# A change to a kernel

A Trainium2 kernel in Tile for eight cores. Each change is traced through the code before it is run; then its result is given, and at the end why.

## The inputs

From the reference program:

~~~python
D_MODEL = 1024
BATCH = 1
SEQ = 256
DEPTH = 2
N_A = DEPTH // 2
N_B = DEPTH - N_A
N_HEADS = 8
HEAD_DIM = D_MODEL // (2 * N_HEADS)
V_DIM = 2 * HEAD_DIM
CONV_WIDTH = 3
N_GROUPS = 4
EXPERTS_PER_GROUP = 4
N_EXPERTS = N_GROUPS * EXPERTS_PER_GROUP
TOP_K = 2
D_EXPERT = D_MODEL // 2
Q_BLOCK = 128
EPS = 1e-6
NEG_INF = -1e30
kernel_name = "yoco_shortconv_diffattn_hmoe_adaln"
_drawn_inputs = setup_float32
def setup_float32(seed: int = 0) -> dict:
    key = jax.random.key(0)
    ks = iter(jax.random.split(key, 40))
    D = D_MODEL
    f32 = jnp.float32
    def nrm(shape, s):
        return jax.random.normal(next(ks), shape, f32) * s
    return {
        "x": nrm((BATCH, SEQ, D), 1.0),
        "c": nrm((BATCH, D), 1.0),
        "mod_w": nrm((DEPTH, D, 6 * D), 0.5 * D ** -0.5),
        "mod_b": nrm((DEPTH, 6 * D), 0.02),
        "norm_mix_g": 1.0 + nrm((DEPTH, D), 0.02),
        "norm_ffn_g": 1.0 + nrm((DEPTH, D), 0.02),
        "conv_in_w": nrm((N_A, D, 3 * D), D ** -0.5),
        "conv_w": nrm((N_A, CONV_WIDTH, D), CONV_WIDTH ** -0.5),
        "conv_b": nrm((N_A, D), 0.02),
        "conv_out_w": nrm((N_A, D, D), D ** -0.5),
        "kv_mod_w": nrm((D, 2 * D), 0.5 * D ** -0.5),
        "kv_mod_b": nrm((2 * D,), 0.02),
        "kv_norm_g": 1.0 + nrm((D,), 0.02),
        "kv_w": nrm((D, 2 * D), D ** -0.5),
        "q_w": nrm((N_B, D, D), D ** -0.5),
        "lam_q1": nrm((N_B, HEAD_DIM), 0.1),
        "lam_k1": nrm((N_B, HEAD_DIM), 0.1),
        "lam_q2": nrm((N_B, HEAD_DIM), 0.1),
        "lam_k2": nrm((N_B, HEAD_DIM), 0.1),
        "subln_g": 1.0 + nrm((N_B, V_DIM), 0.02),
        "o_w": nrm((N_B, D, D), D ** -0.5),
        "router_group_w": nrm((DEPTH, D, N_GROUPS), D ** -0.5),
        "router_group_b": nrm((DEPTH, N_GROUPS), 0.01),
        "router_exp_w": nrm((DEPTH, D, N_EXPERTS), D ** -0.5),
        "router_exp_b": nrm((DEPTH, N_EXPERTS), 0.01),
        "exp_w1": nrm((DEPTH, N_EXPERTS, D, D_EXPERT), D ** -0.5),
        "exp_w3": nrm((DEPTH, N_EXPERTS, D, D_EXPERT), D ** -0.5),
        "exp_w2": nrm((DEPTH, N_EXPERTS, D_EXPERT, D), D_EXPERT ** -0.5),
        "final_norm_g": 1.0 + nrm((D,), 0.02),
    }
def setup_float32(seed=0):
    import zlib
    import numpy as np
    out = dict(_drawn_inputs(seed))
    spreads = {}
    factors = {'norm_mix_g': 3.212,
     'norm_ffn_g': 3.769,
     'conv_b': 6.073,
     'kv_mod_b': 5.704,
     'kv_norm_g': 8.0,
     'lam_q1': 4.506,
     'lam_k1': 5.762,
     'lam_q2': 4.751,
     'lam_k2': 8.0,
     'subln_g': 7.807,
     'router_group_b': 6.49,
     'router_exp_b': 7.587,
     'final_norm_g': 2.743}
    for name, (base, spread) in spreads.items():
        noise = np.random.default_rng([zlib.crc32(name.encode()), seed]).standard_normal(out[name].shape)
        drawn = base * np.exp(spread * noise) if base else spread * noise
        out[name] = __import__('jax').numpy.asarray(drawn.astype(out[name].dtype))
    for name, factor in factors.items():
        out[name] = (out[name] * factor).astype(out[name].dtype)
    return out
def setup_inputs():
    return {k: jnp.asarray(v).astype(jnp.bfloat16) for k, v in setup_float32(0).items()}
~~~

## The kernel

This version passes the check below. Parts that the changes do not touch are left out, as marked.

~~~python
import math
from concourse import mybir
import concourse.bass as bass
ALL = ("core_a", "core_b", "hbm")
G = [list(range(8))]
BF = mybir.dt.bfloat16
F32 = mybir.dt.float32
F16 = mybir.dt.float16
ALU = mybir.AluOpType
AF = mybir.ActivationFunctionType
AX = mybir.AxisListType
EPS = 1e-6
LAMBDA_INIT = 0.8 - 0.6 * math.exp(-0.3)
CAP = 64
LIM = CAP
YS = 16.0
def input_shard_spec():
    return {
        "kv_mod_w": (None, ALL),
        "kv_mod_b": (ALL,),
        "conv_w": (None, None, ALL),
        "conv_b": (None, ALL),
        "conv_out_w": (None, None, ALL),
        "q_w": (None, None, ALL),
        "o_w": (None, None, ALL),
        "router_group_w": (None, ALL, None),
        "router_exp_w": (None, ALL, None),
    }
def kernel(tc, ins, outs):
    nc = tc.nc
    V, S, P, T = nc.vector, nc.scalar, nc.gpsimd, nc.tensor
    import contextlib
    with contextlib.ExitStack() as st:
        wp = st.enter_context(tc.sbuf_pool(name="wp", bufs=1))
        sb = st.enter_context(tc.sbuf_pool(name="sb", bufs=1))
        ps = st.enter_context(tc.psum_pool(name="ps", bufs=1))
        st.enter_context(tc.manual_schedule())
        def sbt(shape, dt, name, tag=None):
            return sb.tile(shape, dt, name=name, tag=tag or name)
        def p1(shape, dt=F32):
            return ps.tile(shape, dt, name="b1", tag="b1", bufs=8)
        x_sb = wp.tile([128, 2, 1024], BF, name="x_sb")
        c_sb = wp.tile([128, 8], BF, name="c_sb")
        parA = wp.tile([36, 128], BF, name="parA")
        parB = wp.tile([17, 128], BF, name="parB")
        mbr = wp.tile([1, 1792], BF, name="mbr")
        lam4 = wp.tile([4, 64], BF, name="lam4")
        modwa = [wp.tile([128, 8, 256], BF, name=f"modwa{l}", tag="modwa") for l in range(2)]
        modwb = [wp.tile([128, 8, 512], BF, name=f"modwb{l}", tag="modwb") for l in range(2)]
        kvmw = wp.tile([128, 8, 256], BF, name="kvmw")
        ciw = wp.tile([128, 8, 3, 128], BF, name="ciw")
        cow = wp.tile([128, 8, 128], BF, name="cow")
        w1 = [[wp.tile([128, 8, 512], BF, name=f"w1_{l}{e}") for e in range(2)] for l in range(2)]
        w3 = [[wp.tile([128, 8, 512], BF, name=f"w3_{l}{e}") for e in range(2)] for l in range(2)]
        w2 = [[wp.tile([128, 4, 1024], BF, name=f"w2_{l}{e}") for e in range(2)] for l in range(2)]
        qw = wp.tile([128, 8, 128], BF, name="qw")
        kvw = wp.tile([128, 8, 2, 128], BF, name="kvw")
        ow = wp.tile([128, 8, 128], BF, name="ow")
        nc.sync.dma_start(out=c_sb[:], in_=ins["c"][0, :].rearrange("(p k) -> p k", p=128))
        xv = ins["x"][0].rearrange("(t p) d -> p t d", p=128)
        for t in range(2):
            (S if t else nc.sync).dma_start(out=x_sb[:, t, :], in_=xv[:, t, :])
        mhalf = sbt([128, 2], F32, "mhalf")
        V.memset(mhalf[:], -0.5)
        act0 = sbt([128, 2], F32, "act0")
        S.activation(act0[:], mhalf[:], AF.Tanh, scale=0.5)
        pid = nc.partition_id()
        LAG = 3
        bulk = []
        gate = [None]
        def dep(ins_, on):
            tc.add_manual_dep(ins_.ins, on.ins.name, mybir.DependencyInfo(mybir.DependencyClass.Sync, mybir.DependencyReason.DATA), reason="load order")
        def load(out, in_):
            d = nc.sync.dma_start(out=out, in_=in_)
            if len(bulk) >= LAG:
                dep(d, bulk[-LAG])
            if gate[0] is not None:
                dep(d, gate[0])
                gate[0] = None
            bulk.append(d)
        def small(out, in_):
            nc.sync.dma_start(out=out, in_=in_)
        def rows(ap):
            return ap.rearrange("(k p) n -> p k n", p=128)
        def expert(n, l, e):
            return ins[n][l, bass.ds(e, 1)].rearrange("o k n -> (o k) n")
        def load_moda(l):
            load(modwa[l][:], ins["mod_w"][l, :, bass.ds(pid * 256, 256)].rearrange("(p k) n -> p k n", p=128))
        def load_modb(l):
            m = ins["mod_w"][l, :, bass.ds(pid * 512 + 2048, 512)].rearrange("(p k) n -> p k n", p=128)
            for h in range(2):
                load(modwb[l][:, h * 4 : (h + 1) * 4, :], m[:, h * 4 : (h + 1) * 4, :])
        def load_ciw(i, k0=0, k1=8):
            load(ciw[:, k0:k1, i, :], rows(ins["conv_in_w"][0, :, bass.ds(pid * 128 + 1024 * i, 128)])[:, k0:k1, :])
        def load_kv(i):
            load(kvw[:, :, i, :], rows(ins["kv_w"][:, bass.ds(pid * 128 + 1024 * i, 128)]))
        def load_up(l, e, pieces=range(4)):
            for i in pieces:
                t, n, h = ((w1, "exp_w1"), (w3, "exp_w3"))[i // 2] + (i % 2,)
                load(t[l][e][:, h * 4 : (h + 1) * 4, :], rows(expert(n, l, pid * 2 + e))[:, h * 4 : (h + 1) * 4, :])
        def load_down(l, e, pieces=range(2)):
            for h in pieces:
                load(w2[l][e][:, h * 2 : (h + 1) * 2, :], rows(expert("exp_w2", l, pid * 2 + e))[:, h * 2 : (h + 1) * 2, :])
        def behind(ins_):
            gate[0] = ins_
        load_moda(0)
        load_ciw(1)
        load_ciw(2, 0, 4)
        S.dma_start(out=mbr[:, 0:256], in_=ins["mod_b"][0:1, bass.ds(pid * 256, 256)])
        S.dma_start(out=parA[0:16, :], in_=ins["norm_mix_g"].rearrange("l (j p) -> (l j) p", p=128))
        R_NM, R_CW, R_CB, R_NF = 0, 16, 19, 20
        ones_f = sbt([128, 128], F32, "ones_f")
        V.memset(ones_f[:], 1.0)
        ones_b = sbt([128, 128], BF, "ones_b")
        V.memset(ones_b[:], 1.0)
        one2 = sbt([1, 2], BF, "one2")
        V.memset(one2[:], 0.0)
        V.memset(one2[:, 0:1], 1.0)
        mone = sbt([128, 2], F32, "mone")
        V.memset(mone[:], -1.0)
        slopes = sbt([128, 8], F32, "slopes")
        for h in range(8):
            V.memset(slopes[:, h : h + 1], 2.0 ** -(h + 1))
        z = sbt([128, 258], F32, "z")
        V.memset(z[:, 0:2], 0.0)
        lalls = []
        for l in range(2):
            lall = sbt([128, 9, 62], F32, f"lall{l}")
            V.memset(lall[:, 8, :], 0.0)
            V.memset(lall[:, 8, 20:21], EPS)
            V.memset(lall[:, 8, 41:42], EPS)
            lalls.append(lall)
        salls = []
        for l in range(2):
            s_ = sbt([128, 9, 2], F32, f"sall{l}")
            V.memset(s_[:, 8, :], EPS)
            salls.append(s_)
        id_f = sbt([128, 128], F32, "id_f")
        P.affine_select(out=id_f[:], in_=ones_f[:], pattern=[[-1, 128]], compare_op=ALU.is_equal, fill=0.0, base=0, channel_multiplier=1)
        tri_f = sbt([128, 128], F32, "tri_f")
        P.affine_select(out=tri_f[:], in_=ones_f[:], pattern=[[1, 128]], compare_op=ALU.is_ge, fill=0.0, base=0, channel_multiplier=-1)
        iota_i = sbt([128, CAP], mybir.dt.int32, "iota_i")
        P.iota(iota_i[:], pattern=[[1, CAP]], base=1, channel_multiplier=0)
        di = []
        for qt in range(2):
            n = 128 * (qt + 1)
            d_ = sbt([128, n], mybir.dt.int32, f"di{qt}", tag=("zc", "cg")[qt])
            P.iota(d_[:], pattern=[[1, n]], base=-128 * qt, channel_multiplier=-1)
            di.append(d_)
        P.dma_start(out=parA[16:19, :], in_=ins["conv_w"][0])
        P.dma_start(out=parA[19:20, :], in_=ins["conv_b"][:, :])
        P.dma_start(out=parA[20:36, :], in_=ins["norm_ffn_g"].rearrange("l (j p) -> (l j) p", p=128))
        rw = wp.tile([128, 2, 20], BF, name="rw")
        rb = wp.tile([128, 2, 20], BF, name="rb")
        id_b = sbt([128, 128], BF, "id_b")
        V.tensor_copy(id_b[:], id_f[:])
        id_h = sbt([128, 128], F16, "id_h")
        V.tensor_copy(id_h[:], id_f[:])
        tri_b = sbt([128, 128], BF, "tri_b")
        V.tensor_copy(tri_b[:], tri_f[:])
        iota_b = sbt([128, CAP], BF, "iota_b")
        V.tensor_copy(iota_b[:], iota_i[:])
        xsq = sbt([128, 2, 1024], BF, "xsq", tag="g1")
        xss = sbt([128, 2], F32, "xss")
        ct = sbt([128, 8], F32, "ct")
        S.activation(ct[:], c_sb[:], AF.Tanh, scale=0.5)
        S.activation(xsq[:, 0, :], x_sb[:, 0, :], AF.Square, accum_out=xss[:, 0:1])
        S.dma_start(out=mbr[:, 256:768], in_=ins["mod_b"][0:1, bass.ds(pid * 512 + 2048, 512)])
        ct2 = sbt([128, 8], F32, "ct2")
        V.tensor_scalar(ct2[:], ct[:], 0.5, 0.5, op0=ALU.mult, op1=ALU.add)
# ... lines 171 to 176 left out
        def gemv(out, parts):
            tiles = [(w, b0, j) for w, b0, n in parts for j in range(n)]
            for i, (w, b0, j) in enumerate(tiles):
                T.matmul(out[:, i, :], mbr[:, b0 + j * 128 : b0 + (j + 1) * 128], one2[:], start=i == 0, stop=False)
            for h in range(2):
                for i, (w, b0, j) in enumerate(tiles):
                    for k in range(4 * h, 4 * h + 4):
                        T.matmul(out[:, i, :], w[:, k, j * 128 : (j + 1) * 128], cact[:, k, :], start=False, stop=k == 7 and i == len(tiles) - 1)
        def gather(pairs, inside=None):
            with tc.collective(replica_groups=G, shared_outs=[o for o, _ in pairs], sems=len(pairs)) as cc:
                if inside:
                    inside()
                for (o, i), sem in zip(pairs, cc.sems):
                    inc = cc.remote_dma_broadcast_einops(o, i, remote_sem=sem, repeat="R p f -> S p R f")
                    assert inc == 16
                for (o, i), sem in zip(pairs, cc.sems):
                    cc.wait_inc(sem, 16, acquire=[o])
        def warm(n):
            if not n:
                return
            wt = p1([128, 128])
            for _ in range(n):
                T.matmul(wt[:], ones_b[:], ones_b[:], start=True, stop=True)
        warm(34)
        xms = sbt([128, 2], F32, "xms")
        V.tensor_scalar(xms[:], xss[:], 1.0 / 1024, EPS, op0=ALU.mult, op1=ALU.add)
        xr = sbt([128, 2], F32, "xr")
        mp0 = p1([128, 2, 2])
        gemv(mp0, [(modwa[0], 0, 2)])
        warm(5)
        xo = sbt([128, 2, 128], BF, "xo")
        V.tensor_copy(xo[:], x_sb[:, :, bass.ds(pid * 128, 128)])
        m0s = sbt([128, 2], F32, "m0s")
        i_m0 = V.tensor_reduce(m0s[:], mp0[:], axis=AX.X, op=ALU.add)
        m0 = sbt([128, 8, 2], F32, "m0")
        gather([(m0[:], m0s[:])], lambda: P.tensor_tensor(xr[:], xms[:], mhalf[:], op=ALU.pow))
        behind(i_m0)
        load_ciw(2, 4, 8)
        load_ciw(0)
        load_modb(0)
        small(rw[:, :, 0:4], ins["router_group_w"].rearrange("l p n -> p l n"))
        small(rw[:, :, 4:20], ins["router_exp_w"].rearrange("l p n -> p l n"))
        load(cow[:], rows(ins["conv_out_w"][0]))
        xd = sbt([128, 2, 128], F16, "xd")
        for t in range(2):
            V.tensor_scalar(xd[:, t, :], id_h[:], xr[:, t : t + 1], None, op0=ALU.mult)
        xtp = [p1([128, 2, 256]) for _ in range(4)]
        for q in range(4):
            for k in range(2):
                for t in range(2):
                    T.matmul(xtp[q][:, k, t * 128 : (t + 1) * 128], x_sb[:, t, (2 * q + k) * 128 : (2 * q + k + 1) * 128], xd[:, t, :], start=True, stop=True)
        pt = p1([128, 36], BF)
        T.transpose(pt[:], parA[:], id_b[0:36, 0:36])
        fm = sbt([128, 36], F32, "fm")
        V.tensor_copy(fm[:], pt[:])
        xop = p1([128, 256], BF)
        for t in range(2):
            T.transpose(xop[:, t * 128 : (t + 1) * 128], xo[:, t, :], id_b[:])
        m0f = m0[:].rearrange("p r j -> p (r j)").rearrange("p (v k) -> p v k", v=2)
        a0 = sbt([128, 8], F32, "a0")
        V.scalar_tensor_tensor(a0[:], m0f[:, 1, :], 1.0, fm[:, R_NM : R_NM + 8], op0=ALU.add, op1=ALU.mult)
        b0 = m0f[:, 0, :]
        warm(9)
        h0 = sbt([128, 8, 256], F16, "h0", tag="g3")
        for k in range(8):
            xk = xtp[k // 2][:, k % 2, :]
            if k in (2, 5, 7):
                S.activation(h0[:, k, :], xk, AF.Identity, bias=b0[:, k : k + 1], scale=a0[:, k : k + 1])
            else:
                V.tensor_scalar(h0[:, k, :], xk, a0[:, k : k + 1], b0[:, k : k + 1], op0=ALU.mult, op1=ALU.add)
        e16s = sbt([16, 8], BF, "e16s")
        V.tensor_add(e16s[:], id_b[0:16, 0:8], id_b[0:16, 8:16])
        e16 = sbt([16, 8, 128], BF, "e16")
        V.tensor_copy(e16[:], e16s[:].unsqueeze(2).broadcast_to([16, 8, 128]))
        slope = sbt([128, 1], F32, "slope")
        V.tensor_copy(slope[:], slopes[:, bass.ds(pid, 1)])
        alibi, dfs = [], []
        for qt in range(2):
            n = 128 * (qt + 1)
            df = sbt([128, n], F32, f"df{qt}", tag=("bv", "ex0")[qt])
            V.tensor_scalar(df[:], di[qt][:], slope[:], None, op0=ALU.mult)
            dfs.append(df)
        gown = sbt([128, 3], F32, "gown")
        for i, r in enumerate((R_NF, R_NF + 8)):
            V.tensor_copy(gown[:, i : i + 1], fm[:, bass.ds(pid + r, 1)])
        xT = sbt([128, 256], F32, "xT0", tag="x3T")
        V.tensor_copy(xT[:], xop[:])
        L1 = {}
        def late_params():
            ptb = p1([128, 17], BF)
            T.transpose(ptb[:], parB[:], id_b[0:17, 0:17])
            fmB = sbt([128, 17], F32, "fmB")
            V.tensor_copy(fmB[:], ptb[:])
            V.tensor_copy(gown[:, 2:3], fmB[:, bass.ds(pid + 9, 1)])
            gsub = sbt([128, 1], F32, "gsub")
            V.tensor_scalar(gsub[:], fmB[:, 8:9], 1.0 - LAMBDA_INIT, None, op0=ALU.mult)
            lp4 = p1([64, 4], BF)
            T.transpose(lp4[:], lam4[:], id_b[0:4, 0:4])
            lt4 = sbt([64, 4], F32, "lt4")
            V.tensor_copy(lt4[:], lp4[:])
            lt = sbt([64, 2], F32, "lt")
            V.tensor_mul(lt[:], lt4[:, 0:2], lt4[:, 2:4])
            lsp = p1([128, 2])
            T.matmul(lsp[:], ones_f[0:64, :], lt[:], start=True, stop=True)
            le = sbt([128, 2], F32, "le")
            S.activation(le[:], lsp[:], AF.Exp)
            neglam = sbt([128, 1], F32, "neglam")
            V.scalar_tensor_tensor(neglam[:], le[:, 1:2], -LAMBDA_INIT, le[:, 0:1], op0=ALU.add, op1=ALU.subtract)
            L1.update(gsub=gsub, fmB=fmB, neglam=neglam)
        up = [p1([128, 256]) for _ in range(3)]
        korder = range(8)
        for i in (1, 2, 0):
            for k in korder:
                T.matmul(up[i][:], ciw[:, k, i, :], h0[:, k, :], start=k == 0, stop=k == 7)
        cg = sbt([128, 256], F32, "cg")
        S.copy(cg[:], up[1][:])
        V.tensor_mul(z[:, 2:258], up[2][:], cg[:])
        zc = sbt([128, 256], F32, "zc")
        V.tensor_scalar(zc[:], z[:, 2:258], fm[:, R_CW + 2 : R_CW + 3], fm[:, R_CB : R_CB + 1], op0=ALU.mult, op1=ALU.add)
        V.scalar_tensor_tensor(zc[:], z[:, 1:257], fm[:, R_CW + 1 : R_CW + 2], zc[:], op0=ALU.mult, op1=ALU.add)
        V.scalar_tensor_tensor(zc[:], z[:, 0:256], fm[:, R_CW : R_CW + 1], zc[:], op0=ALU.mult, op1=ALU.add)
        ycf = sbt([128, 132], F32, "ycf")
        yc = ycf[:].bitcast(F16)
        mp0b = p1([128, 4, 2])
        gemv(mp0b, [(modwb[0], 256, 4)])
        i_yc = V.scalar_tensor_tensor(yc[:, 0:256], up[0][:], 1.0 / YS, zc[:], op0=ALU.mult, op1=ALU.mult)
        V.tensor_reduce(ycf[:, 128:132], mp0b[:], axis=AX.X, op=ALU.add)
        yaf = sbt([128, 8, 132], F32, "yaf", tag="g4")
        ya = yaf[:].bitcast(F16)
        gather([(yaf[:], ycf[:])])
        for qt, df in enumerate(dfs):
            n = 128 * (qt + 1)
            al = sbt([128, n], BF, f"al{qt}")
            P.affine_select(out=al[:], in_=df[:], pattern=[[-1, n]], compare_op=ALU.is_ge, fill=-1e30, base=128 * qt, channel_multiplier=1)
            alibi.append(al)
        behind(i_yc)
        load_up(0, 0, [0])
        small(rb[:, :, 0:4], ins["router_group_b"][:, :].partition_broadcast(128))
        small(rb[:, :, 4:20], ins["router_exp_b"][:, :].partition_broadcast(128))
        load_up(0, 0, [1, 2])
        warm(28)
        def own_columns(l, mb):
            own = sbt([128, 4], F32, f"own{l}")
            mc = sbt([128, 4, 8], F32, f"mc{l}")
            V.tensor_copy(mc[:].rearrange("p v k -> p (v k)").rearrange("p (r j) -> p r j", j=4), mb)
            V.tensor_copy(own[:], mc[:, :, bass.ds(pid, 1)].rearrange("p v o -> p (v o)"))
            L1[f"mc{l}"] = mc
            return own
        def ffn_params(l, own):
            arow = sbt([128, 1], F32, f"arow{l}")
            V.scalar_tensor_tensor(arow[:], own[:, 2:3], 1.0, gown[:, l : l + 1], op0=ALU.add, op1=ALU.mult)
            rws = sbt([128, 20], F32, f"rws{l}")
            V.tensor_scalar(rws[:], rw[:, l, :], arow[:], None, op0=ALU.mult)
            return arow, rws
        def ffn_shift(l, own):
            mc = L1[f"mc{l}"]
            def early():
                rf = rfs[l]
                cp = p1([128, 20])
                T.matmul(cp[:], own[:, 1:2].broadcast_to([128, 128]), rf[:], start=True, stop=True)
                lsb = sbt([128, 62], F32, f"lsb{l}")
                V.tensor_copy(lsb[:, 42:62], cp[:])
                return lsb
            def late(evac):
                bhl = sbt([128, 2, 8], BF, f"bhl{l}")
                V.tensor_copy(bhl[:, 0, :], mc[:, 1, :])
                V.tensor_sub(bhl[:, 1, :], mc[:, 1, :], bhl[:, 0, :])
                bp = p1([16, 128], BF)
                T.transpose(bp[:], bhl[:].rearrange("p a k -> p (a k)"), id_b[:])
                bT = sbt([16, 128], BF, f"bT{l}")
                evac()
                V.tensor_copy(bT[:], bp[:])
                return bT
            return early, late
        def project(allx, w):
            pp = p1([128, 256])
            for k in range(8):
                T.matmul(pp[:], w[:, k, :], allx[:, k, 0:256], start=k == 0, stop=k == 7)
            return pp
        def residual(pp, gate_ap, xold, name):
            xnew = sbt([128, 256], F32, name)
            V.scalar_tensor_tensor(xnew[:], pp[:], gate_ap, xold[:], op0=ALU.mult, op1=ALU.add)
            return xnew
        def overflow(l, xT, own, xall, pos, rstd, cwb):
            wu = w1[l][0], w3[l][0]
            wd = w2[l][0]
            pr = sbt([128, 2], F32, f"ov_pr{l}", tag="ov_pr")
            cwe = sbt([128, 2], F32, f"ov_cw{l}", tag="ov_cw")
            so = sbt([128, 2, CAP], F16, f"ov_so{l}", tag="ov_so")
            sx = sbt([128, 2, CAP], BF, f"ov_sx{l}", tag="ov_sx")
            tok = sbt([CAP, 8, 128], F16, f"ov_tok{l}", tag="m_hg")
            ho = sbt([128, 8, CAP], BF, f"ov_ho{l}", tag="zc")
            tho = sbt([CAP, 512], F32, f"ov_th{l}", tag="m_th")
            go = sbt([CAP, 512], F32, f"ov_go{l}", tag="m_gg")
            hido = sbt([CAP, 512], BF, f"ov_hid{l}", tag="cg")
            hidt = sbt([128, 4, CAP], BF, f"ov_hidt{l}", tag="m_sq")
            yo = sbt([CAP, 128], BF, f"ov_yo{l}", tag="ov_yo")
            sco = sbt([CAP, 256], BF, f"ov_sc{l}", tag="m_xa")
            shift = L1[f"mc{l}"][:, 1, :].unsqueeze(2).broadcast_to([128, 8, CAP])
            with tc.For_i(0, 16, 1) as e:
                for t_, n in ((wu[0], "exp_w1"), (wu[1], "exp_w3")):
                    nc.sync.dma_start(out=t_[:], in_=rows(expert(n, l, e)))
                nc.sync.dma_start(out=wd[:, :, 0:128], in_=rows(expert("exp_w2", l, e)[:, bass.ds(pid * 128, 128)]))
                V.tensor_scalar(pr[:], pos[:, :, bass.ds(e, 1)].rearrange("p t o -> p (t o)"), float(-LIM), None, op0=ALU.add)
                V.tensor_mul(cwe[:], cwb[:, :, bass.ds(e, 1)].rearrange("p t o -> p (t o)"), rstd[:])
                with tc.For_i(0, (256 - LIM + CAP - 1) // CAP, 1):
                    for t in range(2):
# ... lines 384 to 386 left out
                    for q in range(2):
# ... lines 388 to 390 left out
                        V.tensor_copy(tok[:, 4 * q : 4 * q + 4, :], tkp[:])
                    hpo = p1([128, 8, CAP], F16)
                    for k in range(8):
                        T.transpose(hpo[:, k, :], tok[:, k, :], id_h[0:CAP, 0:CAP])
                    V.tensor_tensor(ho[:], hpo[:], shift, op=ALU.add)
                    hpair = []
                    for w in wu:
                        h_ = p1([CAP, 512])
                        for k in range(8):
                            T.matmul(h_[:], ho[:, k, :], w[:, k, :], start=k == 0, stop=k == 7)
                        hpair.append(h_)
                    S.activation(tho[:], hpair[0][:], AF.Tanh, scale=0.5)
                    V.scalar_tensor_tensor(go[:], tho[:], 1.0, hpair[0][:], op0=ALU.add, op1=ALU.mult)
                    V.tensor_mul(hido[:], go[:], hpair[1][:])
                    htp = p1([128, 4, CAP], BF)
                    for j in range(4):
                        T.transpose(htp[:, j, :], hido[:, j * 128 : (j + 1) * 128], id_b[0:CAP, 0:CAP])
                    V.tensor_copy(hidt[:], htp[:])
                    yo_ = p1([CAP, 128])
# ... lines 410 to 413 left out
                    for t in range(2):
                        T.transpose(tpo[:, t * 128 : (t + 1) * 128], sx[:, t, :], id_b[:])
                    V.tensor_copy(sco[:], tpo[:])
                    opo = p1([128, 256])
                    T.matmul(opo[:], yo[:], sco[:], start=True, stop=True)
                    V.scalar_tensor_tensor(xT[:], opo[:], own[:, 3:4], xT[:], op0=ALU.mult, op1=ALU.add)
        def moe(l, xT, fp, x_loads, y_loads, before_a2a, after_a2a):
            own, arow, rws, shift_early, shift_late = fp
            sq = sbt([128, 256], BF, f"sq{l}", tag="m_sq")
            S.activation(sq[:], xT[:], AF.Square, scale=1.0 / 32)
            xa = sbt([128, 256], BF, f"xa{l}", tag="m_xa")
            V.tensor_scalar(xa[:], xT[:], arow[:], None, op0=ALU.mult)
            lsb = shift_early()
            lp = p1([128, 42])
            T.matmul(lp[:, 0:20], xT[:, 0:128], rws[:], start=True, stop=True)
            T.matmul(lp[:, 21:41], xT[:, 128:256], rws[:], start=True, stop=True)
            for t in range(2):
                T.matmul(lp[:, t * 21 + 20 : t * 21 + 21], sq[:, t * 128 : (t + 1) * 128], ones_b[:, 0:1], start=True, stop=True)
            xp = p1([128, 256], BF)
            for t in range(2):
                T.transpose(xp[:, t * 128 : (t + 1) * 128], xa[:, t * 128 : (t + 1) * 128], id_b[:])
            bT = shift_late(lambda: V.tensor_copy(lsb[:, 0:42], lp[:]))
            xb = sbt([128, 256], BF, f"xb{l}", tag="m_xb")
            i_xb = S.copy(xb[:], xp[:])
            lall = lalls[l]
            xall = sbt([128, 8, 256], BF, f"xall{l}", tag="g1")
            gather([(lall[:, 0:8, :], lsb[:]), (xall[:], xb[:])])
            behind(i_xb)
            x_loads()
            hp = [p1([128, 2, 128]) for _ in range(4)]
            for k in range(8):
                T.matmul(hp[k // 2][:, k % 2, :], bT[:], e16[:, k, :], start=k % 2 == 0, stop=False)
            warm(24)
            lg = sbt([128, 62], F32, f"lg{l}", tag="m_lg")
            V.tensor_reduce(lg[:], lall[:].rearrange("p r f -> p f r"), axis=AX.X, op=ALU.add)
            lv = lg[:, 0:42].rearrange("p (t f) -> p t f", t=2)
            rstd = sbt([128, 2], F32, f"rstd{l}", tag="m_rstd")
            P.tensor_tensor(rstd[:], lv[:, :, 20:21].rearrange("p t o -> p (t o)"), mhalf[:], op=ALU.pow)
            lo = sbt([128, 2, 20], F32, f"lo{l}", tag="m_lo")
            for t in range(2):
                V.scalar_tensor_tensor(lo[:, t, :], lv[:, t, 0:20], rstd[:, t : t + 1], lg[:, 42:62], op0=ALU.mult, op1=ALU.add)
            gmax = sbt([128, 2], F32, f"gmax{l}", tag="m_gmax")
            V.tensor_reduce(gmax[:], lo[:, :, 0:4], axis=AX.X, op=ALU.max)
            pen = sbt([128, 2, 4], F32, f"pen{l}", tag="m_pen")
            V.tensor_tensor(pen[:], lo[:, :, 0:4], gmax[:].unsqueeze(2).broadcast_to([128, 2, 4]), op=ALU.is_lt)
            em = sbt([128, 2, 16], F32, f"em{l}", tag="m_em")
            for t in range(2):
                V.scalar_tensor_tensor(
                    em[:, t, :].rearrange("p (g e) -> p g e", g=4),
                    pen[:, t, :].unsqueeze(2).broadcast_to([128, 4, 4]),
                    -1e30,
                    lo[:, t, 4:20].rearrange("p (g e) -> p g e", g=4),
# ... lines 466 to 471 left out
            mask = sbt([128, 2, 16], BF, f"mask{l}", tag="m_mask")
            V.tensor_tensor(mask[:], em[:], top[:, :, 1:2].broadcast_to([128, 2, 16]), op=ALU.is_ge)
            rk = p1([128, 2, 16])
            T.matmul(rk[:, 0, :], tri_b[:], mask[:, 0, :], start=True, stop=True)
            T.matmul(rk[:, 1, :], ones_b[:], mask[:, 0, :], start=True, stop=False)
            T.matmul(rk[:, 1, :], tri_b[:], mask[:, 1, :], start=False, stop=True)
            warm(11)
            pos = sbt([128, 2, 16], F32, f"pos{l}", tag="m_pos")
            V.tensor_mul(pos[:], rk[:], mask[:])
            most = sbt([128, 1], mybir.dt.int32, f"most{l}")
            sel = sbt([128, 2, 2, CAP], F16, f"sel{l}", tag="m_sel")
            pown = sbt([128, 2, 2], F32, f"pown{l}", tag="m_pown")
            V.tensor_copy(pown[:], pos[:, :, bass.ds(pid * 2, 2)])
            for t in range(2):
                for e in range(2):
                    V.tensor_scalar(sel[:, t, e, :], iota_b[:], pown[:, t, e : e + 1], rstd[:, t : t + 1], op0=ALU.is_equal, op1=ALU.mult)
            gd = sbt([128, 2, 4], F32, f"gd{l}", tag="m_gd")
            V.tensor_reduce(most[:], rk[:, 1, :], axis=AX.X, op=ALU.max)
            ed = sbt([128, 2, 16], F32, f"ed{l}", tag="m_ed")
            dd = sbt([128, 2], F32, f"dd{l}", tag="m_dd")
# ... lines 492 to 521 left out
            def build_sw(t):
                V.tensor_tensor(
                    sw[:, t],
                    iota_b[:].unsqueeze(1).broadcast_to([128, 16, CAP]),
                    pos[:, t, :].unsqueeze(2).broadcast_to([128, 16, CAP]),
                    op=ALU.is_equal,
                )
# ... lines 529 to 532 left out
            def up_mm(e, w):
                h_ = p1([128, 4, CAP])
                for j in range(4):
                    for k in range(8):
                        T.matmul(h_[:, j, :], w[:, k, j * 128 : (j + 1) * 128], hg[:, k, e * CAP : (e + 1) * CAP], start=k == 0, stop=k == 7)
                return h_
            def hidden(e):
                th = sbt([128, 4, CAP], F32, f"th{l}{e}", tag="m_th")
                S.activation(th[:], hh[e, 0][:], AF.Tanh, scale=0.5)
                gg = sbt([128, 4, CAP], F32, f"gg{l}{e}", tag="m_gg")
                V.scalar_tensor_tensor(gg[:], th[:], 1.0, hh[e, 0][:], op0=ALU.add, op1=ALU.mult)
                hid = sbt([128, 4, CAP], BF, f"hid{l}{e}", tag=f"m_hid{e}")
                V.tensor_mul(hid[:], gg[:], hh[e, 1][:])
                hids[e] = hid
            def combine_matrices():
                for h in range(4):
                    tp = p1([128, 2, 256], BF)
                    for r in range(2):
                        for t in range(2):
                            e = 2 * (h * 2 + r)
                            T.transpose(tp[:, r, t * 128 : (t + 1) * 128], sw[:, t, e : e + 2, :].rearrange("p e c -> p (e c)"), id_b[:])
                    (V.tensor_copy if h % 2 else S.copy)(sc[:, h * 2 : (h + 1) * 2, :], tp[:])
            def combine_weights():
                cwo = sbt([128, 2, 2], BF, f"cwo{l}", tag="m_cwo")
                V.tensor_copy(cwo[:], cwb[:, :, bass.ds(pid * 2, 2)])
                wsp = p1([128, 1])
                for e in range(2):
                    for t in range(2):
                        T.matmul(wsp[e * CAP : (e + 1) * CAP, :], sel[:, t, e, :], cwo[:, t, e : e + 1], start=t == 0, stop=t == 1)
                V.tensor_copy(ws[:], wsp[:])
            ws = sbt([128, 1], F32, f"ws{l}", tag="m_ws")
            yp = []
            def down_mm(e, js):
                if not yp:
                    yp.extend(p1([128, 256]) for _ in range(4))
                for n in range(4):
                    for j in js:
                        T.matmul(yp[n][e * CAP : (e + 1) * CAP, :], hids[e][:, j, :], w2[l][e][:, j, n * 256 : (n + 1) * 256], start=j == 0, stop=j == 3)
# ... lines 571 to 576 left out
            if l == 0:
# ... lines 578 to 581 left out
                combine_matrices()
            else:
                hh[1, 1] = up_mm(1, w3[l][1])
                hidden(1)
# ... lines 586 to 590 left out
            for n in range(4):
                dst = ys[:, 2 * n : 2 * n + 2, :].rearrange("p r f -> p (r f)")
                if n % 2:
                    i_ys = V.tensor_scalar(dst, yp[n][:], ws[:], None, op0=ALU.mult)
                else:
                    S.activation(dst, yp[n][:], AF.Copy, scale=ws[:])
            before_a2a()
            yr = sbt([128, 8, 128], BF, f"yr{l}", tag="m_yr")
            with tc.collective(replica_groups=G, shared_outs=[yr[:]], sems=1) as cc:
                inc = cc.remote_dma_broadcast_einops(yr[:], ys[:], remote_sem=cc.sems[0], rearrange="R P S F -> S P R F")
                cc.wait_inc(cc.sems[0], inc, acquire=[yr[:]])
            behind(i_ys)
            y_loads()
            n_most = nc.values_load(most[127:128, 0:1], min_val=0, max_val=256)
            with tc.If(n_most > LIM):
                overflow(l, xT, own, xall, pos, rstd, cwb)
            after_a2a()
            op_ = p1([128, 256])
            for r in range(8):
                T.matmul(op_[:], yr[:, r, :], sc[:, r, :], start=r == 0, stop=r == 7)
            xnew = sbt([128, 256], F32, f"xmoe{l}", tag="m_xmoe")
            V.scalar_tensor_tensor(xnew[:], op_[:], own[:, 3:4], xT[:], op0=ALU.mult, op1=ALU.add)
            return xnew
        rfs = []
        for l in range(2):
            rf = sbt([128, 20], F32, f"rwF{l}")
            V.tensor_copy(rf[:], rw[:, l, :])
            V.tensor_copy(lalls[l][:, 8, 42:62], rb[:, l, :])
            rfs.append(rf)
        def ffn_inputs(l, mb, allx, w, gscale, xold, name):
            own = own_columns(l, mb)
            pp = project(allx, w)
            g = own[:, 0:1]
            if gscale != 1.0:
                gs = sbt([128, 1], F32, f"gs{l}")
                V.tensor_scalar(gs[:], g, gscale, None, op0=ALU.mult)
                g = gs[:]
            arow, rws = ffn_params(l, own)
            shift_early, shift_late = ffn_shift(l, own)
            return residual(pp, g, xold, name), (own, arow, rws, shift_early, shift_late)
        xT, fp0 = ffn_inputs(0, yaf[:, :, 128:132], ya, cow, YS, xT, "x1T")
        x2f = sbt([128, 132], F32, "x2f")
        x2b = x2f[:].bitcast(BF)
        x2af = sbt([128, 8, 132], F32, "x2af", tag="g1")
        x2all = x2af[:].bitcast(BF)
        def layer1_gemv(i):
            mp1 = p1([128, 2, 2])
            gemv(mp1, [((modwa[1], 768, 2), (kvmw, 1536, 2))[i]])
            V.tensor_reduce(x2f[:, 128 + 2 * i : 130 + 2 * i], mp1[:], axis=AX.X, op=ALU.add)
        def loads_x1():
            load_up(0, 0, [3])
            load_down(0, 0)
            load_up(0, 1)
            small(parB[0:8, :], ins["kv_norm_g"].rearrange("(j p) -> j p", p=128))
            small(parB[8:9, :], ins["subln_g"][:, :])
            small(parB[9:17, :], ins["final_norm_g"].rearrange("(j p) -> j p", p=128))
            for i, n in enumerate(("lam_q1", "lam_q2", "lam_k1", "lam_k2")):
                small(lam4[i : i + 1, :], ins[n][:, :])
            small(mbr[:, 768:1024], ins["mod_b"][1:2, bass.ds(pid * 256, 256)])
            small(mbr[:, 1024:1536], ins["mod_b"][1:2, bass.ds(pid * 512 + 2048, 512)])
            small(mbr[:, 1536:1792], ins["kv_mod_b"].rearrange("(o n) -> o n", o=1))
            load_down(0, 1)
            load_moda(1)
            load(kvmw[:], ins["kv_mod_w"].rearrange("(p k) n -> p k n", p=128))
            load(qw[:], rows(ins["q_w"][0]))
        def loads_y1():
            load_kv(0)
        def after_y0():
            layer1_gemv(0)
            late_params()
            warm(20)
        xT = moe(0, xT, fp0, loads_x1, loads_y1, lambda: None, after_y0)
        def ssq_partial(xT, tag):
            sq = sbt([128, 256], BF, f"sq{tag}", tag="m_sq")
            S.activation(sq[:], xT[:], AF.Square, scale=1.0 / 32)
            sp = p1([128, 2])
            for t in range(2):
                T.matmul(sp[:, t : t + 1], sq[:, t * 128 : (t + 1) * 128], ones_b[:, 0:1], start=True, stop=True)
            s_ = sbt([128, 2], F32, f"ssp{tag}")
            V.tensor_copy(s_[:], sp[:])
            return s_
        def rstd_of(sall, tag):
            s_ = sbt([128, 2], F32, f"ssum{tag}")
            V.tensor_reduce(s_[:], sall[:].rearrange("p r f -> p f r"), axis=AX.X, op=ALU.add)
            r_ = sbt([128, 2], F32, f"rstd{tag}")
            P.tensor_tensor(r_[:], s_[:], mhalf[:], op=ALU.pow)
            return r_
        i_x2 = V.tensor_copy(x2b[:, 0:256], xT[:])
        layer1_gemv(1)
        ss2 = ssq_partial(xT, "a")
        gather([(x2af[:], x2f[:]), (salls[0][:, 0:8, :], ss2[:])])
        behind(i_x2)
        warm(26)
        load_kv(1)
        load_modb(1)
        load(ow[:], rows(ins["o_w"][0]))
        load_up(1, 0, [0, 1, 2])
        m1 = x2af[:, :, 128:132]
        m1c = sbt([128, 4, 8], F32, "m1c")
        V.tensor_copy(m1c[:, 0:2, :].rearrange("p v k -> p (v k)").rearrange("p (r j) -> p r j", j=2), m1[:, :, 0:2])
        V.tensor_copy(m1c[:, 2:4, :].rearrange("p v k -> p (v k)").rearrange("p (r j) -> p r j", j=2), m1[:, :, 2:4])
        aq = sbt([128, 8], F32, "aq")
        V.scalar_tensor_tensor(aq[:], m1c[:, 1, :], 1.0, fm[:, R_NM + 8 : R_NM + 16], op0=ALU.add, op1=ALU.mult)
        akv = sbt([128, 8], F32, "akv")
        V.scalar_tensor_tensor(akv[:], m1c[:, 3, :], 1.0, L1["fmB"][:, 0:8], op0=ALU.add, op1=ALU.mult)
        qws = sbt([128, 8, 128], BF, "qws")
        kvws = sbt([128, 8, 2, 128], BF, "kvws", tag="g5")
        def scale_v(out, w, a, k):
            V.tensor_scalar(out, w, a[:, k : k + 1], None, op0=ALU.mult)
        def scale_s(out, w, a, k):
            S.activation(out, w, AF.Copy, scale=a[:, k : k + 1])
        for k in range(8):
            scale_v(qws[:, k, :], qw[:, k, :], aq, k)
# ... lines 704 to 732 left out
        rbb = sbt([128, 256], F32, "rbb")
# ... lines 734 to 749 left out
        bv = sbt([128, 128], F32, "bv")
        sp = {}
        for qt in (1, 0):
# ... lines 753 to 756 left out
        for qt in (1, 0):
# ... lines 758 to 767 left out
        for qt in (1, 0):
# ... lines 769 to 776 left out
        def make_v(t):
            V.scalar_tensor_tensor(vv[:, t, :], vp[:, t, :], rs2[:, t : t + 1], bv[:], op0=ALU.mult, op1=ALU.add)
        make_v(0)
        aT, rc, e2, aas = {}, {}, {}, {}
        for qt in (1, 0):
# ... lines 782 to 785 left out
        def e2_of(qt):
            V.tensor_scalar(e2[qt][:], ex[qt][:, 1, :], rc[qt][:, 1:2], neglam[:], op0=ALU.mult, op1=ALU.mult)
        def aa_of(qt):
            V.scalar_tensor_tensor(aas[qt][:], ex[qt][:, 0, :], rc[qt][:, 0:1], e2[qt][:], op0=ALU.mult, op1=ALU.add)
# ... lines 790 to 796 left out
        for qt in (1, 0):
# ... lines 798 to 810 left out
        for qt in (1, 0):
# ... lines 812 to 819 left out
        on = sbt([128, 2, 128], BF, "on")
# ... lines 821 to 834 left out
        xT, fp1 = ffn_inputs(1, m1b, oall, ow, 1.0, xT, "x3T")
        def loads_x3():
            load_down(1, 0)
            load_up(1, 1, [1, 2, 3])
            load_down(1, 1)
        xT = moe(1, xT, fp1, loads_x3, lambda: None, lambda: None, lambda: warm(19))
# ... lines 841 to 857 left out
~~~

## The check

Each version is built for the chip and then run in the instruction-level simulator with its race detector on. The run must end, and the outputs must be finite and agree with the reference within bounds. A version can fail by a data race, a semaphore race, a deadlock, NaN or inf, wrong values, a read of memory that it has not written, or a refusal by the build. The simulator fills memory that was never written with NaN and refuses most reads of bytes that still belong to an earlier tile. Tile gives a tile its slot at its first write; tiles of one tag take their slots in the order in which the code first writes them, while other ready work may be reordered; a deadlock over slots is found when the kernel is built. The race detector takes semaphore waits and drains, with what follows from them, as order. Queue order serves between TensorE's matmuls and transposes, except in the row-tile case below; on another engine it does not order a compute instruction's write after an earlier compute instruction's read, whatever the distance. It also counts as data races, when nothing orders them, two engines on one PSUM bank and 32-partition quadrant, reads included; two matmuls from different row tiles of one tiling mode into one bank and quadrant; and two Pool instructions in which different Q7 cores both read or both write the same 16 partitions, the cores being counted from each operand's start partition. A wait on an engine's compute instruction covers its earlier compute instructions. Most reads of SBUF or PSUM bytes last written under another tensor's name are refused, padding included.

## Change 1, to the kernel above

~~~diff
--- before.py
+++ after.py
@@ -92,6 +92,8 @@
                 load(modwb[l][:, h * 4 : (h + 1) * 4, :], m[:, h * 4 : (h + 1) * 4, :])
         def load_ciw(i, k0=0, k1=8):
             load(ciw[:, k0:k1, i, :], rows(ins["conv_in_w"][0, :, bass.ds(pid * 128 + 1024 * i, 128)])[:, k0:k1, :])
+        def load_cow(k0, k1):
+            load(cow[:, k0:k1, :], rows(ins["conv_out_w"][0])[:, k0:k1, :])
         def load_kv(i):
             load(kvw[:, :, i, :], rows(ins["kv_w"][:, bass.ds(pid * 128 + 1024 * i, 128)]))
         def load_up(l, e, pieces=range(4)):
@@ -121,7 +123,7 @@
         slopes = sbt([128, 8], F32, "slopes")
         for h in range(8):
             V.memset(slopes[:, h : h + 1], 2.0 ** -(h + 1))
-        z = sbt([128, 258], F32, "z")
+        z = sbt([128, 258], F16, "z")
         V.memset(z[:, 0:2], 0.0)
         lalls = []
         for l in range(2):
@@ -144,7 +146,7 @@
         di = []
         for qt in range(2):
             n = 128 * (qt + 1)
-            d_ = sbt([128, n], mybir.dt.int32, f"di{qt}", tag=("zc", "cg")[qt])
+            d_ = sbt([128, n], mybir.dt.int32, f"di{qt}", tag=("on", "rbb")[qt])
             P.iota(d_[:], pattern=[[1, n]], base=-128 * qt, channel_multiplier=-1)
             di.append(d_)
         P.dma_start(out=parA[16:19, :], in_=ins["conv_w"][0])
@@ -216,15 +218,17 @@
         load_modb(0)
         small(rw[:, :, 0:4], ins["router_group_w"].rearrange("l p n -> p l n"))
         small(rw[:, :, 4:20], ins["router_exp_w"].rearrange("l p n -> p l n"))
-        load(cow[:], rows(ins["conv_out_w"][0]))
+        load_cow(0, 4)
         xd = sbt([128, 2, 128], F16, "xd")
         for t in range(2):
             V.tensor_scalar(xd[:, t, :], id_h[:], xr[:, t : t + 1], None, op0=ALU.mult)
         xtp = [p1([128, 2, 256]) for _ in range(4)]
+        xnT = sbt([128, 8, 256], F16, "xnT", tag="g2")
         for q in range(4):
             for k in range(2):
                 for t in range(2):
                     T.matmul(xtp[q][:, k, t * 128 : (t + 1) * 128], x_sb[:, t, (2 * q + k) * 128 : (2 * q + k + 1) * 128], xd[:, t, :], start=True, stop=True)
+            (S.copy if q % 2 else V.tensor_copy)(xnT[:, 2 * q : 2 * q + 2, :], xtp[q][:])
         pt = p1([128, 36], BF)
         T.transpose(pt[:], parA[:], id_b[0:36, 0:36])
         fm = sbt([128, 36], F32, "fm")
@@ -239,28 +243,15 @@
         warm(9)
         h0 = sbt([128, 8, 256], F16, "h0", tag="g3")
         for k in range(8):
-            xk = xtp[k // 2][:, k % 2, :]
-            if k in (2, 5, 7):
-                S.activation(h0[:, k, :], xk, AF.Identity, bias=b0[:, k : k + 1], scale=a0[:, k : k + 1])
+            if k in (2, 6):
+                S.activation(h0[:, k, :], xnT[:, k, :], AF.Identity, bias=b0[:, k : k + 1], scale=a0[:, k : k + 1])
             else:
-                V.tensor_scalar(h0[:, k, :], xk, a0[:, k : k + 1], b0[:, k : k + 1], op0=ALU.mult, op1=ALU.add)
-        e16s = sbt([16, 8], BF, "e16s")
-        V.tensor_add(e16s[:], id_b[0:16, 0:8], id_b[0:16, 8:16])
-        e16 = sbt([16, 8, 128], BF, "e16")
-        V.tensor_copy(e16[:], e16s[:].unsqueeze(2).broadcast_to([16, 8, 128]))
-        slope = sbt([128, 1], F32, "slope")
-        V.tensor_copy(slope[:], slopes[:, bass.ds(pid, 1)])
-        alibi, dfs = [], []
-        for qt in range(2):
-            n = 128 * (qt + 1)
-            df = sbt([128, n], F32, f"df{qt}", tag=("bv", "ex0")[qt])
-            V.tensor_scalar(df[:], di[qt][:], slope[:], None, op0=ALU.mult)
-            dfs.append(df)
-        gown = sbt([128, 3], F32, "gown")
-        for i, r in enumerate((R_NF, R_NF + 8)):
-            V.tensor_copy(gown[:, i : i + 1], fm[:, bass.ds(pid + r, 1)])
-        xT = sbt([128, 256], F32, "xT0", tag="x3T")
-        V.tensor_copy(xT[:], xop[:])
+                (P if k in (3, 7) else V).tensor_scalar(h0[:, k, :], xnT[:, k, :], a0[:, k : k + 1], b0[:, k : k + 1], op0=ALU.mult, op1=ALU.add)
+        cwd = sbt([128, 3, 128], F16, "cwd")
+        for w in range(3):
+            V.tensor_scalar(cwd[:, w, :], id_h[:], fm[:, R_CW + w : R_CW + w + 1], None, op0=ALU.mult)
+        cbs = sbt([128, 1], F32, "cbs")
+        V.tensor_scalar(cbs[:], fm[:, R_CB : R_CB + 1], 1.0 / YS, None, op0=ALU.mult)
         L1 = {}
         def late_params():
             ptb = p1([128, 17], BF)
@@ -289,32 +280,51 @@
             for k in korder:
                 T.matmul(up[i][:], ciw[:, k, i, :], h0[:, k, :], start=k == 0, stop=k == 7)
         cg = sbt([128, 256], F32, "cg")
-        S.copy(cg[:], up[1][:])
+        S.activation(cg[:], up[1][:], AF.Copy, scale=1.0 / YS)
         V.tensor_mul(z[:, 2:258], up[2][:], cg[:])
-        zc = sbt([128, 256], F32, "zc")
-        V.tensor_scalar(zc[:], z[:, 2:258], fm[:, R_CW + 2 : R_CW + 3], fm[:, R_CB : R_CB + 1], op0=ALU.mult, op1=ALU.add)
-        V.scalar_tensor_tensor(zc[:], z[:, 1:257], fm[:, R_CW + 1 : R_CW + 2], zc[:], op0=ALU.mult, op1=ALU.add)
-        V.scalar_tensor_tensor(zc[:], z[:, 0:256], fm[:, R_CW : R_CW + 1], zc[:], op0=ALU.mult, op1=ALU.add)
-        ycf = sbt([128, 132], F32, "ycf")
-        yc = ycf[:].bitcast(F16)
+        bg = sbt([128, 256], F32, "bg", tag="zc")
+        S.copy(bg[:], up[0][:])
+        fir = p1([128, 256])
+        for w in range(3):
+            T.matmul(fir[:], cwd[:, w, :], z[:, w : w + 256], start=w == 0, stop=w == 2)
+        yc = sbt([128, 256], F16, "yc")
+        i_yc = V.scalar_tensor_tensor(yc[:], fir[:], cbs[:], bg[:], op0=ALU.add, op1=ALU.mult)
         mp0b = p1([128, 4, 2])
         gemv(mp0b, [(modwb[0], 256, 4)])
-        i_yc = V.scalar_tensor_tensor(yc[:, 0:256], up[0][:], 1.0 / YS, zc[:], op0=ALU.mult, op1=ALU.mult)
-        V.tensor_reduce(ycf[:, 128:132], mp0b[:], axis=AX.X, op=ALU.add)
-        yaf = sbt([128, 8, 132], F32, "yaf", tag="g4")
-        ya = yaf[:].bitcast(F16)
-        gather([(yaf[:], ycf[:])])
+        m0b = sbt([128, 4], F32, "m0b")
+        V.tensor_reduce(m0b[:], mp0b[:], axis=AX.X, op=ALU.add)
+        ya = sbt([128, 8, 256], F16, "ya", tag="g4")
+        m0ball = sbt([128, 8, 4], F32, "m0ball")
+        gather([(ya[:], yc[:]), (m0ball[:], m0b[:])])
+        behind(i_yc)
+        load_cow(4, 8)
+        load_up(0, 0, [0])
+        small(rb[:, :, 0:4], ins["router_group_b"][:, :].partition_broadcast(128))
+        small(rb[:, :, 4:20], ins["router_exp_b"][:, :].partition_broadcast(128))
+        load_up(0, 0, [1, 2])
+        warm(40)
+        e16s = sbt([16, 8], BF, "e16s")
+        V.tensor_add(e16s[:], id_b[0:16, 0:8], id_b[0:16, 8:16])
+        e16 = sbt([16, 8, 128], BF, "e16")
+        V.tensor_copy(e16[:], e16s[:].unsqueeze(2).broadcast_to([16, 8, 128]))
+        slope = sbt([128, 1], F32, "slope")
+        V.tensor_copy(slope[:], slopes[:, bass.ds(pid, 1)])
+        alibi, dfs = [], []
+        for qt in range(2):
+            n = 128 * (qt + 1)
+            df = sbt([128, n], F32, f"df{qt}", tag=("bv", "ex0")[qt])
+            V.tensor_scalar(df[:], di[qt][:], slope[:], None, op0=ALU.mult)
+            dfs.append(df)
+        gown = sbt([128, 3], F32, "gown")
+        for i, r in enumerate((R_NF, R_NF + 8)):
+            V.tensor_copy(gown[:, i : i + 1], fm[:, bass.ds(pid + r, 1)])
+        xT = sbt([128, 256], F32, "xT0", tag="x3T")
+        V.tensor_copy(xT[:], xop[:])
         for qt, df in enumerate(dfs):
             n = 128 * (qt + 1)
             al = sbt([128, n], BF, f"al{qt}")
             P.affine_select(out=al[:], in_=df[:], pattern=[[-1, n]], compare_op=ALU.is_ge, fill=-1e30, base=128 * qt, channel_multiplier=1)
             alibi.append(al)
-        behind(i_yc)
-        load_up(0, 0, [0])
-        small(rb[:, :, 0:4], ins["router_group_b"][:, :].partition_broadcast(128))
-        small(rb[:, :, 4:20], ins["router_exp_b"][:, :].partition_broadcast(128))
-        load_up(0, 0, [1, 2])
-        warm(28)
         def own_columns(l, mb):
             own = sbt([128, 4], F32, f"own{l}")
             mc = sbt([128, 4, 8], F32, f"mc{l}")
@@ -436,6 +446,7 @@
             xb = sbt([128, 256], BF, f"xb{l}", tag="m_xb")
             i_xb = S.copy(xb[:], xp[:])
             lall = lalls[l]
+            V.tensor_copy(lall[:, 8, 42:62], rb[:, l, :])
             xall = sbt([128, 8, 256], BF, f"xall{l}", tag="g1")
             gather([(lall[:, 0:8, :], lsb[:]), (xall[:], xb[:])])
             behind(i_xb)
@@ -615,7 +626,6 @@
         for l in range(2):
             rf = sbt([128, 20], F32, f"rwF{l}")
             V.tensor_copy(rf[:], rw[:, l, :])
-            V.tensor_copy(lalls[l][:, 8, 42:62], rb[:, l, :])
             rfs.append(rf)
         def ffn_inputs(l, mb, allx, w, gscale, xold, name):
             own = own_columns(l, mb)
@@ -628,7 +638,7 @@
             arow, rws = ffn_params(l, own)
             shift_early, shift_late = ffn_shift(l, own)
             return residual(pp, g, xold, name), (own, arow, rws, shift_early, shift_late)
-        xT, fp0 = ffn_inputs(0, yaf[:, :, 128:132], ya, cow, YS, xT, "x1T")
+        xT, fp0 = ffn_inputs(0, m0ball[:], ya, cow, YS, xT, "x1T")
         x2f = sbt([128, 132], F32, "x2f")
         x2b = x2f[:].bitcast(BF)
         x2af = sbt([128, 8, 132], F32, "x2af", tag="g1")
~~~

### Trace

1. The diff, in order.
 - `load_cow` is a new helper over `cow[:, k0:k1, :]`.
 - `z` goes from F32 to F16.
 - `di0`/`di1` move from tags `zc`/`cg` to `on`/`rbb`.
 - `cow` is loaded in halves, k 0..3 before the first FIR work and k 4..7 after `behind(i_yc)`.
 - A new `xnT` [128,8,256] F16, tag `g2`, receives the four `xtp` banks. `h0` is computed from it on V, S and now P.
 - `e16`, `slope`, `dfs`, `gown` and `xT` move after the gather.
 - New `cwd` [128,3,128] F16 and `cbs` [128,1] are added.
 - The convolution becomes three matmuls into a new PSUM tile `fir`. `bg` takes tag `zc`. `yc` is its own F16 tile.
 - The gather now has two pairs, `ya` (tag `g4`) and `m0ball`. `warm(28)` becomes `warm(40)`.
 - The `rb` copy into `lall[:, 8, 42:62]` moves into `moe`. `ffn_inputs` takes `m0ball[:]`.

2. Loading `cow`. `load_cow(0, 4)` and `load_cow(4, 8)` cover k 0..7 with matching source slices, so `project`, reading `w[:, k, :]` for k=0..7, finds every byte written. Could the second half close a cycle? It waits for `i_yc` and for the third load before it. `i_yc` needs `fir`, `cbs` and `bg`, which rest on `ciw`, `h0` and `fm`. All of `ciw` is loaded earlier in the same queue, and `cow` is read only after the gather. The chain runs one way.

3. The `di` tags. `di0` is 128×4 = 512 bytes; `on` is 2×128×2 = 512. `di1` is 256×4 = 1024; `rbb` is 256×4 = 1024. The `di` tiles are first written by the iotas, far ahead of `on` and `rbb`, and their last readers are the `df` instructions. Those now come after the gather but still precede `rbb` and `on` in the code. Does the later read block an intermediate tenant? `zc` and `cg` no longer hold `di`, so `bg` and `cg` take their slots without waiting for `df`. Leaving the old tags would have put the `cg` write in front of its release; the retagging removes that.

4. `xnT`. For q=0 V copies columns 0:2 of k, q=1 S copies 2:4, q=2 V 4:6, q=3 S 6:8, so all eight k are written. Each read takes one bank, [2,256] F32 = 2048 bytes, after that bank's four matmuls, and two engines never read one bank here. The output is SBUF F16, so the PSUM write rule is not involved. Other users of `g2` are in left-out lines. `xnT` precedes all later code in first-write order, and its readers are only the `h0` instructions, so release needs nothing later. If `g2` had no other user the growth would be 4096 bytes; the total cannot be formed, as many tiles are left out.

5. `h0`. k=2,6 go to S; k=3,7 to P; k=0,1,4,5 to V. Is P legal? Its operands are `xnT`, `a0`, `b0` and `h0`, all SBUF; the Trainium skill bars GpSimd from PSUM. The old source `xtp` would have been illegal there, but the new one is not PSUM. Both pointer scalars are F32. The two Pool instructions start at partition 0 in every operand, so each Q7 core keeps its own 16 partitions. Slices of `h0` are disjoint, and the matmuls read them with the waits that Tile makes.

6. PSUM slots, eight in tag `b1`. `xop` is now held until the `xT` copy after the gather. Tiles around it are three `up`, `fir`, `mp0b` and the `warm(40)` tile: seven live at most. The older `xtp` and `pt` are released by copies, and `mp0` by a `V.tensor_reduce`, that do not wait for any of these. The `xT` copy reads only `xop`. Each allocation finds a slot, and no reader sits behind the tile it must release.

7. The FIR arithmetic. `cwd[:, w, :]` is the identity scaled per partition by tap w, hence diagonal, and `fir[p, s]` is the sum over w of tap w times `z[p, w+s]`. For w=0 it reads 0:256, w=1 1:257, w=2 2:258, paired with `R_CW`, `R_CW+1`, `R_CW+2`, as the old three lines had. The memset gives `z[:, 0:2]` zeros and the multiply fills 2:258. `start=w == 0` and `stop=w == 2` form one group alone in its bank. The odd w=1 start is 2 bytes in, which is element aligned for F16.

8. Scaling. Old: `up0/16 * (conv + cb)`. New: `cg` carries 1/16, so `fir` is conv/16; `cbs` is cb/16; `(fir + cbs) * bg` is the same value. `YS` is still passed to `ffn_inputs`, which multiplies the gate by 16. Could F16 overflow? `norm_mix_g` is near 3.2, so `up` values are a few units and `z` around one in typical size, far below 65504. The F16 rounding of `xnT`, `cwd` and `z` is finer than that of the BF16 weights.

9. The combining instruction `i_yc` has one PSUM tensor, `fir`; `bg` is SBUF and `cbs` a pointer scalar, so the limit of one PSUM tensor input on VectorE is kept. `bg` is 1024 bytes in tag `zc`, freed after `i_yc`; `ov_ho` (8×64×2 = 1024) comes later.

10. The gather. `zip(pairs, cc.sems)` with `sems=len(pairs)` = 2 gives each pair its own semaphore, waited to 16 with its own `acquire`. `ya` is [128,8,256] from [128,256]; `m0ball` is [128,8,4] from [128,4]; both fit the pattern and are wholly written. `ya` is 4096 bytes against 4224 for `yaf`. `own_columns` rearranges `mb` with r=8, j=4, as before, and `project` takes `ya[:, k, 0:256]`.

11. The moved `rb` copy. Row 8 of `lall` is set by the memsets, then columns 42:62 are overwritten on V before the gather in each `moe` call. Does it collide with remote writes? Those land in rows 0:8 only. The `rb` loads are emitted before `moe`, so the copy is ordered after them, and the reduce reads row 8 after it on the tracked tile. Both l=0 and l=1 pass through this line.

12. Moved names. `e16` is read first in `moe`, `gown` in `ffn_params`, `alibi` in attention, `slope` by `df`; each is still written earlier. `late_params` fills `gown[:, 2:3]` later, from `after_y0`. `xT` is written before `ffn_inputs` uses it.

13. Weighing: no fault was followed to a failure. The riskiest new access is the Pool read of `xnT` into `h0`, legal because `xnT` is an SBUF copy of `xtp`; next is the tag `g2`, whose later tenants are unseen. The forecast is a pass, with the remaining doubt on that tag and on space.

Verdict before the run: it passes the check (chance of passing: 87 in 100).

### Result

The version passed the check.

## Why change 1 passed

A near version deadlocked:

~~~text
concourse.bass_interp.DeadlockException: Deadlock detected!
Tile cg_391 (needed by I-392, InstActivation from kernel.py::283) is waiting for a slot of tag 'cg' (without tag= or offset=, a tile's tag is its name) of pool 'sb' (bufs=1); all of that tag's slots are held by di1_192.
If the tiles on a line above must be live at the same time, raise bufs= for their tag or give some of them another tag.
Core 0, ins I-393, InstTensorTensor from kernel.py::284 deadlocked waiting for instruction I-392, InstActivation from kernel.py::283 to complete in instruction I-393
[cut]
~~~

From that version to this one:

~~~diff
--- before.py
+++ after.py
@@ -147,5 +147,5 @@
         for qt in range(2):
             n = 128 * (qt + 1)
-            d_ = sbt([128, n], mybir.dt.int32, f"di{qt}", tag=("zc", "cg")[qt])
+            d_ = sbt([128, n], mybir.dt.int32, f"di{qt}", tag=("on", "rbb")[qt])
             P.iota(d_[:], pattern=[[1, n]], base=-128 * qt, channel_multiplier=-1)
             di.append(d_)
~~~

The easiest place to break was the slots of tags `zc` and `cg`. The diff moves the readers of `di0` and `di1`, `V.tensor_scalar(df[:], di[qt][:], slope[:], None, op0=ALU.mult)`, from before the convolution to after the gather. A tag with `bufs=1` gives its slot to the next tile only when the earlier tile's last reader is done.

In the near version `di1` still had tag `cg`. The message says so: `cg_391` waits for a slot of tag `cg`, "all of that tag's slots are held by di1_192". `S.activation(cg[:], up[1][:], AF.Copy, scale=1.0 / YS)` thus waits for the `df` read. That read stands later on VectorE, behind `V.tensor_mul(z[:, 2:258], up[2][:], cg[:])`, which waits for `cg`: a cycle. The message names that multiply, I-393, waiting for I-392. `bg`, tag `zc`, would likely have met the same with `di0`.

The line `tag=("on", "rbb")[qt]` keeps it right: `on` and `rbb` are first written in attention, after the `df` reads. Sizes match: 512 bytes for `di0` and `on`, 1024 for `di1` and `rbb`. In the original kernel the `df` lines stood before `cg` and `zc`, so the old tags were safe there. The rule comes from the message and the check's statement on slots.

On a chip. No chip run of this version is shown, and a pass in the simulator leaves that open.

The trace in hindsight. Step 3 decided it: it saw the moved `df` reads and what the old tags would have done.

Step 6's count holds: three `up`, `fir`, `mp0b`, the warm tile and `xop` make seven of the eight slots. `pp`, which `project` allocates later, does not add to it: its matmuls read `ya`, so they wait for the gather, and the three `up` and `fir` were read to make that gather's source `yc`.

Step 4's doubt on `g2` and space rested on left-out lines; the pass settles both for the build. The F16 range in step 8 was a guess at magnitudes; the pass settles it for these inputs.

To carry over. When a change moves a tile's last reader later in a manually scheduled kernel, check that no tile sharing its single-slot tag is first written before that reader, on a path the reader itself must wait behind.
